# A change to a kernel

A Trainium2 kernel in raw Bass. Each change is traced through the code before it is run; then its result is given, and at the end why.

## The inputs

From the reference program:

~~~python
D_MODEL = 1024
BATCH = 1
SEQ = 512
DEPTH = 1
CHUNK = 64
SUB_CHUNK = 16
HG_DK = 128
HG_HEADS = D_MODEL // HG_DK
HG_DV = D_MODEL // HG_HEADS
HG_FD = HG_HEADS * HG_DK
HG_DI = HG_HEADS * HG_DV
LB_TAIL_LOGIT = 2.0
GM_BLOCK = 128
GM_WIDTH = D_MODEL
GM_GROUPS = 8
GM_CG = GM_WIDTH // GM_GROUPS
D_FF = -(-8 * D_MODEL // (3 * 256)) * 256
IN_WIDTH = 2 * HG_FD + 2 * HG_DI + 2 * GM_WIDTH + 2 * D_MODEL
IN_SPLITS = (HG_FD, 2 * HG_FD, 2 * HG_FD + HG_DI, 2 * HG_FD + 2 * HG_DI,
             2 * HG_FD + 2 * HG_DI + GM_WIDTH, 2 * HG_FD + 2 * HG_DI + 2 * GM_WIDTH,
             2 * HG_FD + 2 * HG_DI + 2 * GM_WIDTH + D_MODEL)
DEEPNORM_ALPHA = (2.0 * DEPTH) ** 0.25
DEEPNORM_BETA = (8.0 * DEPTH) ** -0.25
LN_EPS = 1e-5
RMS_EPS = 1e-6
_first_inputs = first_inputs
_narrow_inputs = first_inputs
DEPTH_2 = 2
HEAD_DIM = 64
ATTN_Q_HEADS = 8
ATTN_KV_HEADS = 2
ATTN_GROUP = ATTN_Q_HEADS // ATTN_KV_HEADS
ATTN_WIDTH = ATTN_Q_HEADS * HEAD_DIM
WINDOW = 128
def setup_inputs(seed=0):
    out = dict(first_inputs(seed))
    for name, value in second_inputs(seed + 1).items():
        if name != "x":
            out[name + "_2"] = value
    return out
def setup_inputs(seed=0):
    import zlib
    import numpy as np
    out = dict(_drawn_inputs(seed))
    spreads = {}
    factors = {'norm1_g_2': 5.833,
     'attn_q_norm_g_2': 200.0,
     'attn_k_norm_g_2': 200.0,
     'attn_sinks_2': 64.0,
     'rwkv_w2_2': 64.0,
     'rwkv_a0_2': 8.0,
     'rwkv_k_k_2': 200.0,
     'rwkv_k_a_2': 8.0,
     'rwkv_lnx_g_2': 200.0,
     'rwkv_lnx_b_2': 200.0,
     'norm2_g_2': 29.341}
    for name, (base, spread) in spreads.items():
        noise = np.random.default_rng([zlib.crc32(name.encode()), seed]).standard_normal(out[name].shape)
        drawn = base * np.exp(spread * noise) if base else spread * noise
        out[name] = jnp.asarray(drawn.astype(out[name].dtype))
    for name, factor in factors.items():
        out[name] = (out[name] * factor).astype(out[name].dtype)
    return out
~~~

## The kernel

This version passes the check below. Parts that the changes do not touch are left out, as marked.

~~~python
from contextlib import ExitStack
import numpy as np
import concourse.bass as bass
from concourse import mybir
F32, F32R = mybir.dt.float32, mybir.dt.float32r
ALU, ACT, AX = mybir.AluOpType, mybir.ActivationFunctionType, mybir.AxisListType
P = 128
T = 512
D = 1024
DT = D // P
FF = 2816
FT = FF // P
LAYERS = 2
HEADS = 8
CHUNK = 64
NCH = T // CHUNK
SUB = 16
BLK = 128
NBLK = T // BLK
PAIRS = 4
ALPHA = 2.0 ** 0.25
RWKV_DECAY = float(np.exp(np.float32(-0.5)))
KB = 256
FILLS_1 = 32 + 16 + 4 * 8 + 8 + 44 + 24
FILLS_L = 16 + 32 + 4 + 12 + 4 + 4 + 8 + 44 + 24
LEAD = 4
FILLS = FILLS_1 + LAYERS * FILLS_L + LEAD
SQ_KB, ACC_KB = 88, 90
# ... lines 29 to 35 stand in the diff
FILL_AT = [k for k, x in enumerate(ORDER) if x == "F"]
ADA_AT = [k for k, x in enumerate(ORDER) if x == "A"]
ADA_FIRST = 16
ADA_LATER = 32
CHUNKS_1 = 32 + 16 + 4 * 8 + 8 + 44 + 8
CHUNKS_L = 16 + 32 + 8 + 12 + 8 + 8 + 8 + 44 + 8
def columns(sizes):
    at, out = 0, {}
    for name, n in sizes:
        out[name] = at
        at += n
    return out, at
CONST, N_CONST = columns([("ident", 128), ("ones", 128), ("blk1", 128), ("chunk_start", T), ("upper", 64), ("incl", 64),
                          ("lower0", 64), ("level", 6 * 64), ("eye64", 64), ("band", 256),
                          ("dup", 256), ("cd", 4), ("eps", 4)])
TABLE, N_TABLE = columns([("cos", T), ("sin", T), ("dmat", 8 * 128), ("xi", 4 * 128), ("zeta", 4 * 128), ("rot", 128)])
PAR1, N_PAR1 = columns([("c", 8), ("b_ada", 48), ("lb0", 8), ("lb1", 8), ("hg_w", 1), ("gm_w", 8), ("gm_b", 8),
                        ("b_gate", 16), ("ln1_w", 8), ("ln1_b", 8), ("ln2_w", 8), ("ln2_b", 8)])
PAR2, N_PAR2 = columns([("norm1", 8), ("norm2", 8), ("qg", 1), ("kg", 1), ("sinks", 8), ("mu", 14), ("w0", 4), ("a0", 4),
                        ("k_k", 4), ("k_a", 4), ("r_k", 4), ("ln_g", 4), ("ln_b", 4)])
MASKED = -1.0e30
HG = {"ks": 76, "state": 84, "val_t": 88, "kdec_t": 90, "qs": 32, "qi": 34, "kdec": 38, "o": 40, "rstd": 42, "k": 92, "lf": 96,
      "cum": 98, "e1": 100, "st": 104.5, "rows": 106.5}
COND_KB = 108.5
GATE_A_KB = (92, 94, 96, 100, 102, 98, 76, 78)
V_SUM_KB = 98
RP = {"rn": 0, "kk": 8, "kb": 10, "cs": 98, "ei": 84, "ex": 86, "e": 92, "rk": 94}
RC = {"rb0": 0, "rb1": 2, "kr0": 4, "kr1": 8, "n": 40, "m": 42, "q": 44, "u0": 46, "u1": 48, "us": 50, "w": 51,
      "b_t": 92, "k_t": 94, "v_t": 96, "state": 98, "el": 100}
SLOTS = 13
STEP_AT = {1: ("w", 0), 3: ("u", 0), 5: ("y", 0), 7: ("w", 1), 9: ("u", 1), 11: ("y", 1)}
AT = {"rs": 32, "vt": 34, "kd": 36, "kn": 12, "sc": 40, "q": 60, "qs": 104.5}
RQ, RK, RV, RG = 68, 76, 84, 52
RT_H = {"qr": 0, "kr": 2, "qx": 4, "kz": 6, "t1": 8, "t2": 10, "rs": 12, "kz_t": 14}
# ... lines 70 to 83 left out
SCAN = [3] * (SLOTS * NCH // 2) + [3, 3, 3, 3, 2, 2]
# ... lines 85 to 88 left out
def build(nc, dram, out, scratch):
    ctx = ExitStack()
    with ctx:
# ... lines 92 to 94 left out
        def sem(name):
            if name not in sems:
                sems[name] = ctx.enter_context(nc.semaphore(name))
            return sems[name]
# ... lines 99 to 114 left out
        arena = sb("arena", int(ARENA_KB * KB))
# ... lines 116 to 119 left out
        def A(kb, n=T, at=0):
            lo = int(kb * KB)
            if isinstance(at, int):
                return arena[:, lo + at:lo + at + n]
            return arena[:, bass.ds(lo + at, n)]
        def tile(t, n, at):
            return t[:, at:at + n] if isinstance(at, int) else t[:, bass.ds(at, n)]
        def C(name, n, at=0):
            return tile(con, n, CONST[name] + at)
# ... lines 129 to 132 left out
        def P2(l, name, at=0, n=1):
            return tile(par2, n, l * N_PAR2 + PAR2[name] + at)
        def bank(b, n=512, at=0):
            return psum[:, 512 * b + at:512 * b + at + n]
        def region(table):
            return lambda name, n, at=0: A(table[name], n, at)
        hg, rp, rc, at = (region(table) for table in (HG, RP, RC, AT))
# ... lines 140 to 150 left out
        def chunks(ap, c=CHUNK):
            return ap.rearrange("p (a c) -> p a c", c=c)
# ... lines 153 to 159 left out
        fill_done = sem("fill_done")
# ... lines 161 to 167 left out
        def _(sp):
# ... lines 169 to 200 left out
            for l in range(LAYERS):
                f0 = l * FILLS_L + FILLS_1
                entries(first, f0, ADA_LATER)
                for n, e in enumerate(Z_ORDER):
# ... lines 205 to 239 left out
        def _(pe):
# ... lines 241 to 396 left out
            def hgrn_head(h):
# ... lines 398 to 407 left out
                for cc in range(NCH // 2):
                    for s in range(4):
                        for c in (2 * cc, 2 * cc + 1):
                            ins = mm(bank(6, SUB, 64 * cc + SUB * s)[64 * (c % 2):64 * (c % 2) + 64],
                                     hg("ks", 64, (4 * c + s) * 64), hg("qs", SUB, c * CHUNK + s * SUB), start=True, stop=True)
# ... lines 413 to 415 left out
                for c in range(NCH - 1):
# ... lines 417 to 470 left out
            squares_sum(3)
            idle_products(9)
            first_two(88, 22, 0, lambda k: pe.wait_ge(sem("ln_x"), DT + k + 1))
            next_two(88, 22, 0)
            gemm(92, 23, 40)
            gemm2816(132, 33, FT)
            residual_sum(4)
            idle_products(5)
            squares_sum(4)
            idle_products(11)
            for l in range(LAYERS):
                f0, c0 = l * FILLS_L + FILLS_1, l * (CHUNKS_L // 4) + CHUNKS_1 // 4
                gemm_rms(f0, c0, 0, 24 * l, 2 * l, l)
                def z_fill(q):
                    j = q % 4
                    pe.wait_ge(lo_ready, f0 + q + 1)
                    pe.wait_ge(chunk_out[j], c0 + q // 4 + l * SKEW[j])
                    for k in range(DT):
                        ins = blocks(j, XH, XL, bank(j), [k], [k], k == 0, k == DT - 1)
                        if q == 15 and k < DT - 1:
                            ins.then_inc(half_done, 1)
                    ins.then_inc(fill_done, 1)
                def lora(of, rows, x, out):
                    for n in range(4):
                        if out:
                            pe.wait_ge(sem("rw_lev"), 12 * l + 4 * out - 4 + n + 1)
                        mm(bank(4 + n), A(88, 128, of + 128 * n)[rows], A(x)[rows], start=True, stop=True).then_inc(sem("rw_lora"), 1)
                for q in range(4, 16):
                    z_fill(q)
                    if q == 5:
                        pe.wait_ge(sem("rw_act"), 2 * l + 1)
                        pe.wait_ge(sem("lora_in"), 16 * l + 16)
                        lora(0, slice(0, 64), 40, 0)
                    elif q == 7:
# ... lines 505 to 511 stand in the diff
                        ins.then_inc(sem("rp_ss"), 1)
                emitted = [0]
                def fill(n):
                    for _ in range(n):
                        k, part = divmod(emitted[0], 8)
                        b, late = MID_BANK[k], k >= MID_FIRST
                        if part == 0:
                            pe.wait_ge(lo_ready, f0 + (20 if late else 16) + k + 1)
                            pe.wait_ge(chunk_out[b], c0 + l * SKEW[b] + (14 + (k - MID_FIRST) // 2 if late else 4 + k // 4))
                        if k == 0:
                            pe.wait_ge(sem("rms_x"), 24 * l + 8 + part + 1)
                        ins = blocks(k % 4, XH, XL, bank(b), [part], [part], part == 0, part == 7)
                        if part == 7:
                            ins.then_inc(fill_done, 1)
                        emitted[0] += 1
# ... lines 527 to 533 stand in the diff
                        r = slice(64 * h, 64 * h + 64)
                        ins = mm(bank(b, n, at)[r], left[r], right[r], start=first, stop=last)
                    return ins
                def a_of(c, p, n=64):
                    return A(60, n, 2 * T * p + c * 128)
                def r_of(c, p):
                    return A(60, 64, 2 * T * p + 64 + c * 128)
                def b_of(c, p):
                    return A(76, 64, T * p + 64 * c)
                def k_of(c, p):
                    return A(24, 64, T * p + 64 * c)
                def cell(name, e, p, n=64):
                    return rc(name, n, n * (PAIRS * e + p))
                two = [(e, p) for e in range(2) for p in range(PAIRS)]
                def product(b, left, right):
                    for e, p in two:
                        ins = by_head(b, 64 * (PAIRS * e + p), cell(left, e, p), cell(right, e, p))
                    return ins
                def invert(m, slot):
                    u = f"u{m % 2}"
                    if slot == 0:
                        if m:
                            pe.wait_ge(sem("ri_td"), l * 4 + m)
                        for e, p in two:
                            ins = by_head(6 + e, 128 * p, b_of(2 * m + e, p), a_of(2 * m + e, p, 128), 128)
                        ins.then_inc(sem("ri_s"), 1)
                    elif slot == 1:
                        pe.wait_ge(sem("ri_sd"), l * 4 + m + 1)
                        for e, p in two:
                            ins = by_head(6, 64 * (PAIRS * e + p), a_of(2 * m + e, p), b_of(2 * m + e, p))
                        ins.then_inc(sem("ri_n"), 1)
                    if slot in (1, 2):
                        e = slot - 1
                        if e:
                            pe.wait_ge(sem("ri_kd"), l * 8 + 2 * m + 1)
# ... lines 569 to 578 left out
                    elif slot in (3, 5, 7, 9, 11):
# ... lines 580 to 586 left out
                    elif slot == 12:
                        pe.wait_ge(sem("ri_ud"), l * 20 + 5 * m + 5)
                        if m:
                            pe.wait_ge(sem("rs_yd"), l * NCH + 2 * m)
# ... lines 591 to 594 left out
                def step(c, what):
                    m, e = divmod(c, 2)
                    n = l * NCH + c + 1
                    own, other = 4 + e, 5 - e
                    kr, rb, u = f"kr{m % 2}", f"rb{m % 2}", f"u{m % 2}"
                    at = lambda name, p: rc(name, 64, 64 * p)
                    if what == "w":
                        pe.wait_ge(sem("ri_td"), l * 4 + m + 1)
                        pe.wait_ge(sem("rs_st"), l * NCH + c + 1)
                        for p in range(PAIRS):
                            by_head(own, 64 * p, a_of(c, p), at("state", p), last=False)
                            ins = by_head(own, 64 * p, rc(kr, 64, 128 * (PAIRS * e + p)), cell("v_t", e, p), first=False)
                        ins.then_inc(sem("rs_w"), 1)
                    elif what == "u":
# ... lines 609 to 612 left out
                    else:
                        pe.wait_ge(sem("rs_ud"), n)
                        for p in range(PAIRS):
                            by_head(own, 64 * p, at("state", p), r_of(c, p), last=False)
                            by_head(own, 64 * p, at("us", p), cell(rb, e, p), first=False, last=False)
                            ins = by_head(own, 64 * p, cell("v_t", e, p), rc(kr, 64, 128 * (PAIRS * e + p) + 64), first=False)
                        ins.then_inc(sem("rs_y"), 1)
                        if c == NCH - 1:
# ... lines 621 to 627 left out
                pe.wait_ge(sem("rp_done"), l * PAIRS + PAIRS)
                for m in range(NCH // 2):
# ... lines 630 to 635 left out
                k = SLOTS * NCH // 2
                for c in (NCH - 2, NCH - 1):
# ... lines 638 to 641 left out
                pe.wait_ge(sem("rs_yd"), (l + 1) * NCH)
                for h in range(2):
                    for p in (2 * h, 2 * h + 1):
                        ins = mm(bank(4 + p), C("blk1", 128), A(84, T, p * T), start=True, stop=True)
                    ins.then_inc(sem("ro_m"), 1)
                fill(RO[0])
                for h in range(2):
                    pe.wait_ge(sem("ro_s"), 2 * l + h + 1)
                    for p in (2 * h, 2 * h + 1):
                        ins = mm(bank(4 + p), C("blk1", 128), A(44, T, p * T), start=True, stop=True)
# ... lines 652 to 655 left out
                mm(bank(4), C("blk1", 128), at("rs", T), start=True, stop=True).then_inc(sem("at_ss"), 1)
                transposes(5, lambda k: A(14, 128, 128 * k)).then_inc(sem("av_tr"), 1)
                fill(RO[2])
                def query_squares(p):
                    pe.wait_ge(sem("at_sq"), 5 * l + p + 2)
                    mm(bank(7), C("blk1", 128), at("rs", T), start=True, stop=True).then_inc(sem("at_ss"), 1)
# ... lines 662 to 679 left out
                def attend(p):
# ... lines 681 to 737 left out
                    mm(bank(2), C("blk1", 128), rt("kz_t", T), start=True, stop=True).then_inc(sem("rt_var"), 1)
# ... lines 739 to 749 left out
        def _(act):
# ... lines 751 to 786 left out
            def rms_hi(l, name, t):
                fn(XH[:, t * T:(t + 1) * T], H[:, t * T:(t + 1) * T], ACT.Identity, scale=P2(l, name, t)).then_inc(sem("rms_hi"), 1)
# ... lines 789 to 800 left out
            def ln_rstd(n, kb):
                act.wait_ge(sem("ln_var"), n + 1)
                rstd("ln", 5, 1.0 / D, 0, A(kb), "ln_rstd")
# ... lines 804 to 855 left out
            def take_hgrn(i, j, done):
                kb, func = ((0, ACT.Silu), (16, ACT.Silu), (44, ACT.Sigmoid), (60, ACT.Copy))[j]
                fn(A(kb, T, i * T), bank(j), func).then_inc(done, 1)
# ... lines 859 to 864 left out
            def exponentials(h):
# ... lines 866 to 870 left out
                ks = hg("ks", 2048).rearrange("p (c i s) -> p c i s", c=NCH, i=4)
# ... lines 872 to 893 left out
            def gelu(i):
                nc.scalar.drain()
                for kb in (60, 16):
                    fn(A(kb, 2 * T, 2 * i * T), A(kb, 2 * T, 2 * i * T), ACT.Gelu).then_inc(sem("gm_gelu"), 1)
# ... lines 898 to 1013 left out
                    rms_hi(0, "norm1", t)
            for q in range(4):
                fn(A(16, 2 * T, 2 * q * T), H[:, 2 * q * T:(2 * q + 2) * T], ACT.Square).then_inc(sem("ln_sq"), 1)
            for l in range(LAYERS):
                f0, c0 = l * FILLS_L + FILLS_1, l * (CHUNKS_L // 4) + CHUNKS_1 // 4
                ln_exp_tables()
                hi(f0, 0)
                rms_rstd(2 * l)
                act.dma_start(A(88, 1024), dram["lora"][bass.ds(l, 1)].rearrange("a p n -> (a p) n")).then_inc(sem("lora_in"), 16)
                act.preload_act_table(ACT.Sigmoid)
                for j in range(1, 4):
                    hi(f0, j)
                z_hi = lambda q: hi(f0 + q // 4 * 4, q % 4)
                act.wait_ge(sem("rw_mix"), 14 * l + 2)
                fn(A(40)[0:64], A(40)[0:64], ACT.Tanh)
                fn(A(42), A(42), ACT.Sigmoid).then_inc(sem("rw_act"), 1)
                def lora_out(kb, first, func, name=None):
                    for n in range(4):
                        act.wait_ge(sem("rw_lora"), 12 * l + first + n + 1)
                        bias = {"bias": P2(l, name, n)} if name else {}
                        fn(A(kb, T, n * T), bank(4 + n), func, **bias).then_inc(sem("rw_lev"), 1)
                def decays(p):
                    act.wait_ge(sem("rp_cs"), l * PAIRS + p + 1)
                    fn(rp("e", T), rp("cs", T), ACT.Exp, scale=-RWKV_DECAY)
                    fn(rp("ei", T), rp("cs", T), ACT.Exp, scale=RWKV_DECAY)
                    fn(rp("ex", T), rp("ex", T), ACT.Exp, scale=-RWKV_DECAY).then_inc(sem("rp_e"), 1)
                z_hi(4)
                z_hi(5)
                lora_out(76, 0, ACT.Sigmoid, "w0")
                z_hi(6)
                z_hi(7)
                lora_out(44, 4, ACT.Sigmoid, "a0")
                z_hi(8)
                z_hi(9)
# ... lines 1048 to 1065 stand in the diff
                    if t < DT - 1:
                        act.wait_ge(half_done, 19 * l + t + 1)
                    else:
                        act.wait_ge(fill_done, f0 + 16)
                    fn(XH[:, t * T:(t + 1) * T], A(U_KB[t]), ACT.Copy).then_inc(sem("rms_hi"), 1)
                z_hi(15)
                emitted, taken = [0], [0]
                def take(k):
                    f, b = f0 + (20 if k >= MID_FIRST else 16) + k, MID_BANK[k]
                    buffer = A(92, T, 7 * T) if k == MID - 1 else spill_buffer(k)
                    act.wait_ge(fill_done, f + 1)
                    if 3 < k < MID - 1:
                        act.wait_ge(spilled[k % 4], spill_done(l, k - 4))
                    fn(buffer, bank(b), ACT.Sigmoid if GATE_B <= k < GATE_A else ACT.Copy).then_inc(chunk_out[b], 1)
                    hi(f - k % 4, k % 4)
                    if k == MID - 1:
                        return
                    late = k >= MID_FIRST
                    act.wait_ge(chunk_out[b], c0 + l * SKEW[b] + (15 + (k - MID_FIRST) // 2 if late else 5 + k // 4))
                    act.dma_start(scratch[k], buffer).then_inc(spilled[k % 4], 16)
                def takes(n):
                    emitted[0] += n
                    while 8 * (taken[0] + 1) <= emitted[0]:
                        take(taken[0])
                        taken[0] += 1
                takes(PREP[0])
                for p in range(1, PAIRS):
                    decays(p)
                    takes(PREP[p])
                act.preload_act_table(ACT.Sigmoid)
                def step(c, what):
                    n = l * NCH + c + 1
                    own = 4 + c % 2
                    if what == "w":
                        act.wait_ge(sem("rs_w"), n)
                        fn(rc("w", 256), bank(own, 256), ACT.Copy).then_inc(sem("rs_wd"), 1)
                    elif what == "u":
                        act.wait_ge(sem("rs_u"), n)
                        fn(rc("us", 256), bank(own, 256, 256), ACT.Copy).then_inc(sem("rs_ud"), 1)
                    else:
                        act.wait_ge(sem("rs_y"), n)
                        fn(A(84, 4 * T).rearrange("p (a t) -> p a t", a=PAIRS)[:, :, c * CHUNK:c * CHUNK + CHUNK],
                           chunks(bank(own, 256)), ACT.Copy).then_inc(sem("rs_yd"), 1)
                for m in range(NCH // 2):
                    for slot in range(SLOTS):
# ... lines 1111 to 1113 left out
                        if slot == SLOTS - 1:
                            act.wait_ge(sem("ri_t"), l * 4 + m + 1)
                            fn(rc("b_t", T), bank(6), ACT.Copy)
                            fn(rc("k_t", T), bank(7), ACT.Copy)
                            fn(rc("v_t", T), bank(5), ACT.Copy).then_inc(sem("ri_td"), 1)
                        k = SLOTS * m + slot
                        takes(SCAN[k - 1] if k else PREP[-1])
                k = SLOTS * NCH // 2
                for c in (NCH - 2, NCH - 1):
# ... lines 1123 to 1132 left out
                act.wait_ge(sem("rs_y"), l * NCH + NCH)
# ... lines 1134 to 1137 left out
                two_pairs = lambda kb, h: A(kb, 2 * T, 2 * h * T)
# ... lines 1139 to 1184 left out
                def attend(p):
# ... lines 1186 to 1190 left out
                    for hh in range(2):
# ... lines 1192 to 1197 left out
                        fn(small[:, s + 12:s + 16], small[:, s:s + 4], ACT.Exp, bias=P2(l, "sinks", 2 * p + hh)).then_inc(sem("at_p"), 1)
# ... lines 1199 to 1227 left out
                gate = lambda kb, q: fn(A(kb, 2 * T, 2 * q * T), A(kb, 2 * T, 2 * q * T), ACT.Sigmoid).then_inc(sem("gate_s"), 1)
# ... lines 1229 to 1249 left out
        def _(dve):
            tt, ts, stt, cp = nc.vector.tensor_tensor, nc.vector.tensor_scalar, nc.vector.scalar_tensor_tensor, nc.vector.tensor_copy
            def drain():
                nc.vector.drain()
# ... lines 1254 to 1258 left out
            def centred(n, mean):
                dve.wait_ge(sem("ln_sum"), mean)
                for q in range(4):
                    stt(chunks(A(0, 2 * T, 2 * q * T), T), bc(bank(4), 2), -1.0 / D, chunks(Ht(2 * q, 2), T), ALU.mult, ALU.add)\
# ... lines 1263 to 1277 left out
            def residual(f, step, gate, weighted=False):
                for t in range(DT):
                    h = Ht(t, 1)
                    dve.wait_ge(fill_done, f + step * (t + 1))
                    ins = stt(h, bank(t % 4), mod[:, gate + t:gate + t + 1], h, ALU.mult, ALU.add)
# ... lines 1283 to 1288 left out
                    if t == DT - 1:
                        cp(small[:, 48:49], small[:, 48:49]).then_inc(sem("acc"), 1)
                    if weighted:
                        w = lbt[:, 8 + t:9 + t]
                        if t == 0:
                            ins = ts(A(WSUM_KB), h, w, None, ALU.mult)
                        else:
                            ins = stt(A(WSUM_KB), h, w, A(WSUM_KB), ALU.mult, ALU.add)
                        if t == DT - 1:
                            ins.then_inc(sem("acc"), 1)
            def rms_lo(l, name, n0, t):
                dve.wait_ge(sem("rms_hi"), n0 + t + 1)
                s = slice(t * T, (t + 1) * T)
                stt(XL[:, s], Ht(t, 1), P2(l, name, t), XH[:, s].bitcast(F32), ALU.mult, ALU.subtract).then_inc(sem("rms_x"), 1)
# ... lines 1303 to 1348 left out
            ts(lbs[:, 8:16], lbs[:, 0:8], -1.0, 1.0, ALU.mult, ALU.add)
            drain()
            ts(lbt[:, 0:8], lbs[:, 8:16], -1.0, None, ALU.mult)
# ... lines 1352 to 1354 left out
            cp(A(COND_KB, 256).rearrange("p (k c) -> p k c", c=32)[:, :, 0], cond[:]).then_inc(sem("cond"), 1)
            ts(lbt[:, 8:16], P1("ln1_w", 0, 8), 1.0 / D, None, ALU.mult)
# ... lines 1357 to 1359 left out
            ts(lbt[:, 24:25], lbt[:, 24:25], -1.0 / D / D, None, ALU.mult)
            ts(lbt[:, 25:26], lbt[:, 25:26], 1.0 / D, None, ALU.mult)
            drain()
            ts(lbt[:, 16:24], P1("ln1_b", 0, 8), lbt[:, 25:26], None, ALU.subtract)
            centred(0, 1)
            dve.wait_ge(sem("ln_rstd"), 1)
            for q in range(4):
                x = chunks(A(0, 2 * T, 2 * q * T), T)
                tt(x, x, bc(A(RSTD_KB), 2), ALU.mult)
            for k in range(4):
# ... lines 1370 to 1374 left out
                ts(mod[:, 4 * k:4 * k + 4], mod[:, 4 * k:4 * k + 4], 1.0, None, ALU.add)
                drain()
                t0 = 4 * (k - 2)
                for t in range(t0, t0 + 4):
                    ts(A(16, T, t * T), A(0, T, t * T), mod[:, 8 + t:9 + t], mod[:, t:t + 1], ALU.mult, ALU.add).then_inc(sem("ln_u"), 1)
# ... lines 1380 to 1382 left out
            ts(H[:], H[:], ALPHA, None, ALU.mult)
# ... lines 1384 to 1386 left out
            def ks_part(s):
                return hg("ks", 2048).rearrange("p (c i s) -> p c i s", c=NCH, i=4)[:, :, s, :SUB * (s + 1)]
            def sums(h):
                dve.wait_ge(sem("hg_lf"), h + 1)
                nc.vector.tensor_tensor_scan(hg("cum", T), C("chunk_start", T), hg("lf", T), 0.0, ALU.mult, ALU.add)
                drain()
                tt(hg("lf", T), hg("cum", T), hg("lf", T), ALU.subtract)
                drain()
            def exponents(h):
                ref = chunks(hg("lf", T), SUB)[:, :, 0]
                tt(chunks(hg("qs", T), SUB), chunks(hg("cum", T), SUB), each(ref, SUB), ALU.subtract)
                last = chunks(hg("cum", T))[:, :, CHUNK - 1]
                tt(chunks(hg("kdec", T)), each(last, CHUNK), chunks(hg("cum", T)), ALU.subtract).then_inc(sem("hg_ex"), 1)
                for s in range(4):
                    n = SUB * (s + 1)
                    ins = tt(ks_part(s), each(chunks(hg("lf", T))[:, :, SUB * s], n), chunks(hg("cum", T))[:, :, :n], ALU.subtract)
                ins.then_inc(sem("hg_ex"), 1)
            def operands(h):
                buf = h % 2 * T
                q, k = A(0, T, h * T), hg("k", T, buf)
                dve.wait_ge(sem("hg_exp"), 2 * h + 1)
                tt(hg("qs", T), hg("qs", T), q, ALU.mult)
                tt(hg("kdec", T), hg("kdec", T), k, ALU.mult)
                tt(hg("qi", T, buf), hg("e1", T, buf), q, ALU.mult).then_inc(sem("hg_q"), 1)
                dve.wait_ge(sem("hg_exp"), 2 * h + 2)
                for s in range(4):
                    ins = tt(ks_part(s), ks_part(s), chunks(k)[:, :, :SUB * (s + 1)], ALU.mult)
                ins.then_inc(sem("hg_q"), 1)
# ... lines 1415 to 1420 left out
            def hgrn_head(h):
                buf = h % 2 * T
                if h < HEADS - 1:
                    sums(h + 1)
# ... lines 1425 to 1429 left out
                for p0 in (0, 64):
                    r = slice(p0, p0 + 64)
                    ins = tt(chunks(hg("st", T), 128)[r, :, p0:p0 + 64], chunks(bank(6, 256))[r], bc(C("incl", 64)[r], 4), ALU.mult)
# ... lines 1433 to 1438 left out
                for c in range(NCH - 1):
                    e = hg("e1", T, buf)[:, c * CHUNK + CHUNK - 1:c * CHUNK + CHUNK]
                    ins = stt(hg("state", 128, 128 * c + 128), hg("state", 128, 128 * c), e, bank(4 if c % 2 else 7, 128, 128 * (c // 2)), ALU.mult, ALU.add)
                    if c < NCH - 2:
                        drain()
                ins.then_inc(sem("hg_s"), 1)
                if h < HEADS - 1:
                    operands(h + 1)
# ... lines 1447 to 1455 left out
                stt(hg("o", T), bank(5), P1("hg_w"), A(16, T, h * T), ALU.mult, ALU.mult).then_inc(sem("hg_og"), 1)
            dve.wait_ge(sem("const_in"), 80)
            sums(0)
# ... lines 1459 to 1461 left out
            operands(0)
# ... lines 1463 to 1474 left out
            for q in range(4):
                xc = chunks(A(60, 2 * T, 2 * q * T), T)
                stt(xc, bc(bank(4), 2), -1.0 / D, xc, ALU.mult, ALU.add).then_inc(sem("ln_xc"), 1)
# ... lines 1478 to 1480 left out
            ts(mod[:, 32:40], mod[:, 32:40], 1.0, None, ALU.add)
            dve.wait_ge(sem("const_in"), 112)
            nc.vector.memset(chunks(A(32, 1024), 128)[64:128, :, 0:64], 0.0).then_inc(sem("gm_mask"), 1)
# ... lines 1484 to 1497 left out
            for g in range(8):
                dve.wait_ge(sem("gm_sv"), g + 1)
                tt(chunks(A(40), 128), chunks(bank(5 + 2 * (g % 2)), 128), bc(A(36, 128, g * 128), 4), ALU.add)
# ... lines 1501 to 1530 left out
            cp(mean, bank(6))
            drain()
            stt(mean, bank(4), lbt[:, 24:25], mean, ALU.mult, ALU.add)
            drain()
            for t in range(DT):
                stt(A(Q_KB, T, t * T), A(0, T, t * T), P1("ln1_w", t), mean, ALU.mult, ALU.subtract)
            drain()
            dve.wait_ge(sem("ln_rstd"), 3)
            for q in range(4):
                x = chunks(A(Q_KB, 2 * T, 2 * q * T), T)
                tt(x, x, bc(r0, 2), ALU.mult).then_inc(sem("ln_xc"), 1)
            tt(mean, mean, r0, ALU.mult)
            dve.wait_ge(sem("ln_rstd"), 4)
            for t in range(DT):
                stt(A(0, T, t * T), A(Q_KB, T, t * T), lbt[:, 16 + t:17 + t], r1, ALU.add, ALU.mult).then_inc(sem("ln_u"), 1)
                if t:
                    low(DT, t - 1)
            low(DT, DT - 1)
            for t in range(DT):
                stt(Ht(t, 1), A(Q_KB, T, t * T), P1("ln1_b", t), mean, ALU.add, ALU.add)
            drain()
            ts(H[:], H[:], ALPHA, None, ALU.mult)
            ffn(88, 22, 0)
            residual(132, 3, 40)
            centred(4, 5)
            dve.wait_ge(sem("ln_rstd"), 5)
            for q in range(4):
                x = chunks(A(0, 2 * T, 2 * q * T), T)
                tt(x, x, bc(A(RSTD_KB), 2), ALU.mult).then_inc(sem("ln_u"), 1)
            for t in range(DT):
                rms_lo(0, "norm1", 0, t)
            for h in range(2):
                dve.wait_ge(sem("ln_sq"), 20 + 2 * h + 2)
                tt(A(16 + 8 * h, 2 * T), A(16 + 8 * h, 2 * T), A(20 + 8 * h, 2 * T), ALU.add)
            drain()
            tt(A(16, 2 * T), A(16, 2 * T), A(24, 2 * T), ALU.add)
            drain()
            tt(A(ACC_KB), A(16), A(16, T, T), ALU.add).then_inc(sem("acc"), 1)
            for l in range(LAYERS):
                f0, c0 = l * FILLS_L + FILLS_1, l * (CHUNKS_L // 4) + CHUNKS_1 // 4
                def take(q, j, f):
                    dve.wait_ge(fill_done, f)
                    tt(A(12, T, Z_ORDER[q] * T), bank(j), A(R_KB), ALU.mult).then_inc(chunk_out[j], 1)
# ... lines 1574 to 1580 stand in the diff
                    drain()
                    stt(z, d, P2(l, "mu", t), z, ALU.mult, ALU.add).then_inc(sem("rw_mix"), 1)
# ... lines 1583 to 1590 stand in the diff
                    nc.vector.tensor_tensor_scan(rp("cs", T), C("chunk_start", T), SG, 0.0, ALU.mult, ALU.add)
                    drain()
                    tt(rp("ex", T), rp("cs", T), SG, ALU.subtract).then_inc(sem("rp_cs"), 1)
                for q in range(4, 12):
                    take(q, q % 4, f0 + q + 1)
                    normed(q - 4)
# ... lines 1597 to 1645 stand in the diff
                    return chunks(bank(b), 128)
                def invert(m, slot):
                    u, rb, kr = f"u{m % 2}", f"rb{m % 2}", f"kr{m % 2}"
                    if slot == 0:
                        dve.wait_ge(sem("ri_s"), l * 4 + m + 1)
                        for e in range(2):
                            tt(chunks(rc(u, 256, 256 * e)), half(6 + e)[:, :, 0:64], bc(C("level", 64), PAIRS), ALU.mult)
                            ins = tt(chunks(rc(rb, 256, 256 * e)), half(6 + e)[:, :, 64:128], bc(C("incl", 64), PAIRS), ALU.mult)
                        ins.then_inc(sem("ri_sd"), 1)
                        drain()
                        tt(chunks(rc(u, 512)), chunks(rc(u, 512)), bc(C("eye64", 64), 2 * PAIRS), ALU.add)
                    elif slot == 1:
                        dve.wait_ge(sem("ri_n"), l * 4 + m + 1)
                        tt(chunks(rc("m", 512)), chunks(bank(6)), bc(C("lower0", 64), 2 * PAIRS), ALU.mult)
                        cp(rc("n", 512), bank(6))
                        drain()
                        tt(chunks(rc("m", 512)), chunks(rc("m", 512)), bc(C("eye64", 64), 2 * PAIRS), ALU.add).then_inc(sem("ri_nd"), 1)
                    if slot in (1, 2):
                        e = slot - 1
                        dve.wait_ge(sem("ri_k"), l * 8 + 2 * m + e + 1)
                        tt(chunks(rc(kr, 512, 512 * e), 128), half(7), bc(C("upper", 128), PAIRS), ALU.mult).then_inc(sem("ri_kd"), 1)
                    if slot in (2, 4, 6, 8, 10):
                        v = slot // 2
                        dve.wait_ge(sem("ri_q"), l * 20 + 5 * m + v)
                        tt(chunks(rc("q", 512)), chunks(bank(6)), bc(C("level", 64, 64 * v), 2 * PAIRS), ALU.mult).then_inc(sem("ri_qd"), 1)
                    elif slot in (3, 5, 7, 9, 11):
                        v = slot // 2
                        if v < 5:
                            dve.wait_ge(sem("ri_u"), l * 20 + 5 * m + v)
                            tt(rc("m", 512), rc("m", 512), bank(7), ALU.add).then_inc(sem("ri_md"), 1)
                        else:
                            dve.wait_ge(sem("ri_u"), l * 20 + 5 * m + v)
                        tt(rc(u, 512), rc(u, 512), bank(6), ALU.add).then_inc(sem("ri_ud"), 1)
                def step(c):
                    dve.wait_ge(sem("rs_n"), l * (NCH - 1) + c + 1)
                    tt(rc("state", 256), rc("state", 256), bank(5 - c % 2, 256), ALU.add)
                    drain()
                    el = chunks(rc("el", 32), 8)[:, :, c:c + 1].broadcast_to([P, PAIRS, 64])
                    tt(chunks(rc("state", 256)), chunks(rc("state", 256)), el, ALU.mult).then_inc(sem("rs_st"), 1)
                for m in range(NCH // 2):
# ... lines 1686 to 1691 left out
                step(NCH - 2)
                two_pairs = lambda kb, h: A(kb, 2 * T, 2 * h * T)
                for h in range(2):
                    dve.wait_ge(sem("ro_m"), 2 * l + h + 1)
                    stt(two_pairs(92, h), bank(4 + 2 * h, 2 * T), -1.0 / 64, two_pairs(84, h), ALU.mult, ALU.add).then_inc(sem("ro_c"), 1)
                for h in range(2):
                    y = two_pairs(92, h)
                    dve.wait_ge(sem("ro_r"), 2 * l + h + 1)
                    for p in (2 * h, 2 * h + 1):
                        stt(A(92, T, p * T), A(92, T, p * T), P2(l, "ln_g", p), A(24, T, p * T), ALU.mult, ALU.mult)
                    drain()
                    for p in (2 * h, 2 * h + 1):
                        stt(A(92, T, p * T), A(92, T, p * T), P2(l, "ln_b", p), A(16, T, p * T), ALU.add, ALU.add)
# ... lines 1705 to 1711 left out
                stt(at("kn", T), A(12), P2(l, "kg"), at("rs", T), ALU.mult, ALU.mult).then_inc(sem("ak_n"), 1)
# ... lines 1713 to 1731 left out
                def operands(p):
                    n = l * PAIRS + p
                    q, k = A(RQ, T, p * T), A(RK, T, p * T)
                    dve.wait_ge(sem("at_rs"), 5 * l + p + 2)
                    stt(at("qs", T), at("q", T, p * T), P2(l, "qg"), at("rs", T), ALU.mult, ALU.mult).then_inc(sem("at_q"), 1)
                    drain()
                    dve.wait_ge(sem("rt_rot"), n + 1)
                    tt(rt("t1", T), bank(5), TB("sin", T), ALU.mult)
                    stt(rt("t2", T), bank(6), 0.125, TB("sin", T), ALU.mult, ALU.mult).then_inc(sem("rt_t"), 1)
                    tt(rt("qr", T), q, TB("cos", T), ALU.mult)
                    stt(rt("kr", T), k, 0.125, TB("cos", T), ALU.mult, ALU.mult)
                    drain()
                    tt(rt("qr", T), rt("qr", T), rt("t1", T), ALU.add)
                    tt(rt("kr", T), rt("kr", T), rt("t2", T), ALU.add)
                    drain()
                    tt(chunks(rt("kz", T), 128), chunks(rt("kr", T), 128), bc(TB("zeta", 128, 128 * p), 4), ALU.mult)
                    if p:
                        dve.wait_ge(sem("rt_o"), n)
                    tt(chunks(rt("qx", T), 128), chunks(rt("qr", T), 128), bc(TB("xi", 128, 128 * p), 4), ALU.mult).then_inc(sem("rt_qk"), 1)
                def attend(p):
                    n = l * PAIRS + p
                    dve.wait_ge(sem("at_sc"), n + 1)
                    for hh in range(2):
                        s, sc = 24 * hh, lambda w, a=0: at("sc", w, 1024 * hh + a)
                        nc.vector.memset(sc(128), MASKED)
                        stt(sc(128, 128), bank(4 + 2 * hh, 128, 128), 0.125, C("band", 128, 128), ALU.mult, ALU.add)
                        stt(chunks(sc(768, 256), 256), chunks(bank(4 + 2 * hh, 768, 256), 256), 0.125, bc(C("band", 256), 3), ALU.mult, ALU.add)
                        drain()
                        nc.vector.reduce_max(small[:, s + 4:s + 8], chunks(sc(1024), 256), AX.X)
                        drain()
                        ts(small[:, s:s + 4], small[:, s + 4:s + 8], P2(l, "sinks", 2 * p + hh), -1.0, ALU.max, ALU.mult).then_inc(sem("at_m"), 1)
                    dve.wait_ge(sem("rt_sc"), n + 1)
                    for hh in range(2):
                        ins = tt(chunks(rt("st", T, T * hh), 128), chunks(bank(2 + hh), 128), bc(TB("dmat", 128, 128 * (2 * p + hh)), 4), ALU.mult)
                    ins.then_inc(sem("rt_st"), 1)
                    for hh in range(2):
# ... lines 1768 to 1773 left out
                        pb = chunks(at("sc", 1024, 1024 * hh), 256)
                        tt(pb, pb, each(small[:, s + 20:s + 24], 256), ALU.mult).then_inc(sem("at_pn"), 1)
                    dve.wait_ge(sem("rt_kv"), n + 1)
                    tt(chunks(rt("t1", 384), 128), chunks(bank(2, 384), 128), bc(C("blk1", 128), 3), ALU.mult)
                    drain()
                    for b in range(NBLK - 1):
                        ins = stt(rt("state", 128, 128 * b + 128), rt("state", 128, 128 * b), C("cd", 1, p), rt("t1", 128, 128 * b), ALU.mult, ALU.add)
# ... lines 1781 to 1789 left out
                operands(0)
                for p in range(PAIRS):
                    attend(p)
                    if p < PAIRS - 1:
                        operands(p + 1)
# ... lines 1795 to 1816 left out
def shape_constants():
# ... lines 1818 to 1824 left out
    put("blk1", (r[:, None] // 64 == r[None, :] // 64))
    put("chunk_start", np.broadcast_to(np.arange(T)[None] % CHUNK != 0, (P, T)))
# ... lines 1827 to 1833 left out
    key = np.arange(2 * BLK)
    seen = (key[None] > r[:, None]) & (key[None] <= r[:, None] + BLK)
# ... lines 1836 to 1858 left out
def kernel(**inputs):
# ... lines 1860 to 1895 left out
    parts = {"F": list(fills[FILLS_HG:]), "A": list(ada)}
# ... lines 1897 to 1904 left out
    par2 = np.concatenate([np.concatenate(
        [columns_of(a["norm1_g_2"][l]), columns_of(a["norm2_g_2"][l]), twice(a["attn_q_norm_g_2"][l]), twice(a["attn_k_norm_g_2"][l]),
         np.broadcast_to(a["attn_sinks_2"][l][None], (P, HEADS)), columns_of(a["rwkv_shift_mu_2"][l])]
        + [columns_of(a[f"rwkv_{n}_2"][l].reshape(-1)) for n in ("w0", "a0", "k_k", "k_a", "r_k", "lnx_g", "lnx_b")], axis=1)
# ... lines 1909 to 1926 left out
~~~

## The check

Each version is built for the chip and then run in the instruction-level simulator with its race detector on. The run must end, and the outputs must be finite and agree with the reference within bounds. A version can fail by a data race, a semaphore race, a deadlock, NaN or inf, wrong values, a read of memory that it has not written, or a refusal by the build. The simulator fills memory that was never written with NaN and refuses most reads of bytes that still belong to an earlier tile.

## Change 1, to the kernel above

~~~diff
--- before.py
+++ after.py
@@ -29,7 +29,7 @@
 ROW_KB = 36
 Q_KB, WSUM_KB, MEAN_KB, RSTD_KB, RSTD2_KB = 36, 52, 54, 34, 56
 R_KB, U_KB = 94, (68, 70, 72, 74, 101, 103, 105, 107)
-Z_ORDER = [14, 15] + list(range(14))
+Z_ORDER = [14, 15, 6, 7, 8, 9, 2, 3, 4, 5, 0, 1, 10, 11, 12, 13]
 MIX_HI, MIX_LO = (16, 17, 18, 19, 20, 21, 0, 1), range(8, 16)
 FILLS_HG = 34
 ORDER = "FAAFAAFAAFAA"
@@ -505,7 +505,7 @@
                         lora(0, slice(64, 128), 40, 1)
                     elif q == 9:
                         lora(512, slice(0, 128), 42, 2)
-                    elif q == 13:
+                    elif q == 11:
                         pe.wait_ge(sem("rw_act"), 2 * l + 2)
                         for p in range(PAIRS):
                             ins = mm(bank(4 + p), C("blk1", 128), rp("rn", T, p * T), start=True, stop=True)
@@ -527,7 +527,7 @@
                 fill(PREP[0])
                 for p in range(PAIRS):
                     pe.wait_ge(sem("rp_rk"), 4 * l + p + 1)
-                    mm(bank(4 + p), C("blk1", 128), rp("rk", T, p % 2 * T), start=True, stop=True).then_inc(sem("rp_bn"), 1)
+                    mm(bank(4 + p), C("blk1", 128), rp("rk", T, (p + 1) % 2 * T), start=True, stop=True).then_inc(sem("rp_bn"), 1)
                     fill(PREP[1 + p])
                 def by_head(b, at, left, right, n=64, first=True, last=True):
                     for h in range(2):
@@ -1048,18 +1048,18 @@
                 ln_exp_tables()
                 lora_out(52, 8, ACT.Copy)
                 z_hi(10)
-                decays(0)
-                z_hi(11)
-                act.wait_ge(sem("rw_mix"), 14 * l + 10)
+                act.wait_ge(sem("rw_mix"), 14 * l + 6)
                 for p in range(PAIRS):
                     ins = fn(rp("rn", T, p * T), A(24, T, p * T), ACT.Square, scale=P2(l, "k_k", p))
                 ins.then_inc(sem("rw_act"), 1)
-                z_hi(12)
-                z_hi(13)
+                decays(0)
+                z_hi(11)
                 act.wait_ge(sem("rp_mx"), l + 1)
                 fn(rp("rn", 4 * T), rp("rn", 4 * T), ACT.Ln)
                 nc.scalar.drain()
                 fn(rp("rn", 4 * T), rp("rn", 4 * T), ACT.Exp, scale=-0.5).then_inc(sem("rp_rn"), 1)
+                z_hi(12)
+                z_hi(13)
                 z_hi(14)
                 for t in range(DT):
                     act.wait_ge(sem("rms_u"), 8 * l + t + 1)
@@ -1574,7 +1574,9 @@
                 def normed(t):
                     stt(A(U_KB[t]), Ht(t, 1), P2(l, "norm1", t), A(R_KB), ALU.mult, ALU.mult).then_inc(sem("rms_u"), 1)
                 def shift(t, j):
-                    z, d = A(16, T, t * T), A(60, T, j * T)
+                    if t < 0:
+                        return
+                    z, d = A(16, T, t * T), A(64, T, j % 2 * T)
                     drain()
                     tt(d[:, 1:T], z[:, 0:T - 1], z[:, 1:T], ALU.subtract)
                     ts(d[:, 0:1], z[:, 0:1], -1.0, None, ALU.mult)
@@ -1583,8 +1585,7 @@
                 dve.wait_ge(sem("rms_rstd"), 2 * l + 1)
                 for q in range(4):
                     take(q, q, f0 + q + 1)
-                    if q < 2:
-                        shift(Z_ORDER[q] - 2, q)
+                    shift(Z_ORDER[q] - 2, q)
                 def sums(p):
                     SG = A(76, T, p * T)
                     dve.wait_ge(sem("rw_lev"), 12 * l + p + 1)
@@ -1597,49 +1598,55 @@
                     shift(Z_ORDER[q] - 2, q % 4)
                     if q == 9:
                         sums(0)
+                def bonus(p):
+                    dve.wait_ge(sem("rp_bn"), l * PAIRS + p + 1)
+                    tt(A(16, T, p * T), bank(4 + p), A(32, T, p * T), ALU.mult).then_inc(sem("rp_done"), 1)
+                def key(p):
+                    K, AA = A(24, T, p * T), A(44, T, p * T)
+                    dve.wait_ge(sem("rw_lev"), 12 * l + 4 + p + 1)
+                    ts(rp("kb", T), AA, -1.0, P2(l, "k_a", p), ALU.add, ALU.mult)
+                    drain()
+                    stt(rp("kb", T), rp("kb", T), 1.0, K, ALU.add, ALU.mult)
+                    drain()
+                    stt(rp("rk", T, (p + 1) % 2 * T), A(16, T, p * T), P2(l, "r_k", p), rp("kb", T), ALU.mult, ALU.mult)\
+                        .then_inc(sem("rp_rk"), 1)
+                def operands(p):
+                    R, K = A(16, T, p * T), A(24, T, p * T)
+                    SG, AA = A(76, T, p * T), A(44, T, p * T)
+                    dve.wait_ge(sem("rp_rn"), l + 1)
+                    stt(rp("kk", T), K, P2(l, "k_k", p), rp("rn", T, p * T), ALU.mult, ALU.mult)
+                    drain()
+                    tt(AA, rp("kk", T), AA, ALU.mult)
+                    ar = A(60, 2 * T, p * 2 * T).rearrange("p (c k t) -> p c k t", c=NCH, k=2)
+                    dve.wait_ge(sem("rp_e"), l * PAIRS + p + 1)
+                    stt(ar[:, :, 0, :], chunks(rp("kk", T)), -1.0, chunks(rp("ex", T)), ALU.mult, ALU.mult)
+                    tt(ar[:, :, 1, :], chunks(R), chunks(rp("e", T)), ALU.mult)
+                    cp(rc("el", 8, 8 * p), chunks(rp("e", T))[:, :, CHUNK - 1])
+                    drain()
+                    tt(SG, AA, rp("ei", T), ALU.mult)
+                    tt(K, rp("kb", T), rp("ei", T), ALU.mult)
+                    drain()
+                dve.wait_ge(sem("rp_ss"), l + 1)
+                ts(rp("rn", 4 * T), bank(4, 4 * T), 1e-24, None, ALU.max).then_inc(sem("rp_mx"), 1)
                 for q in range(12, 15):
                     take(q, q % 4, f0 + q + 1)
                     shift(Z_ORDER[q] - 2, q % 4)
-                dve.wait_ge(sem("rp_ss"), l + 1)
-                ts(rp("rn", 4 * T), bank(4, 4 * T), 1e-24, None, ALU.max).then_inc(sem("rp_mx"), 1)
+                    if q == 12:
+                        key(0)
+                    elif q == 13:
+                        operands(0)
                 for t in range(DT):
                     dve.wait_ge(sem("rms_hi"), 24 * l + 8 + t + 1)
                     s = slice(t * T, (t + 1) * T)
                     lo(XL[:, s], A(U_KB[t]), XH[:, s]).then_inc(sem("rms_x"), 1)
                 take(15, 3, f0 + 16)
                 shift(Z_ORDER[15] - 2, 3)
-                def bonus(p):
-                    dve.wait_ge(sem("rp_bn"), l * PAIRS + p + 1)
-                    tt(A(16, T, p * T), bank(4 + p), A(32, T, p * T), ALU.mult).then_inc(sem("rp_done"), 1)
                 drain()
-                for p in range(PAIRS):
-                    n = l * PAIRS + p + 1
-                    R, K = A(16, T, p * T), A(24, T, p * T)
-                    SG, AA = A(76, T, p * T), A(44, T, p * T)
-                    rk = rp("rk", T, p % 2 * T)
-                    if p:
-                        sums(p)
-                    dve.wait_ge(sem("rw_lev"), 12 * l + 4 + p + 1)
-                    ts(rp("kb", T), AA, -1.0, P2(l, "k_a", p), ALU.add, ALU.mult)
-                    drain()
-                    stt(rp("kb", T), rp("kb", T), 1.0, K, ALU.add, ALU.mult)
-                    drain()
-                    stt(rk, R, P2(l, "r_k", p), rp("kb", T), ALU.mult, ALU.mult).then_inc(sem("rp_rk"), 1)
-                    dve.wait_ge(sem("rp_rn"), l + 1)
-                    stt(rp("kk", T), K, P2(l, "k_k", p), rp("rn", T, p * T), ALU.mult, ALU.mult)
-                    drain()
-                    tt(AA, rp("kk", T), AA, ALU.mult)
-                    ar = A(60, 2 * T, p * 2 * T).rearrange("p (c k t) -> p c k t", c=NCH, k=2)
-                    dve.wait_ge(sem("rp_e"), n)
-                    stt(ar[:, :, 0, :], chunks(rp("kk", T)), -1.0, chunks(rp("ex", T)), ALU.mult, ALU.mult)
-                    tt(ar[:, :, 1, :], chunks(R), chunks(rp("e", T)), ALU.mult)
-                    cp(rc("el", 8, 8 * p), chunks(rp("e", T))[:, :, CHUNK - 1])
-                    drain()
-                    tt(SG, AA, rp("ei", T), ALU.mult)
-                    tt(K, rp("kb", T), rp("ei", T), ALU.mult)
-                    drain()
-                    if p:
-                        bonus(p - 1)
+                for p in range(1, PAIRS):
+                    sums(p)
+                    key(p)
+                    operands(p)
+                    bonus(p - 1)
                 bonus(PAIRS - 1)
                 nc.vector.memset(rc("state", 256), 0.0).then_inc(sem("rs_st"), 1)
                 def half(b):
~~~

### Trace

1. Hunks in order.
- `Z_ORDER` becomes `[14,15,6,7,8,9,2,3,4,5,0,1,10,11,12,13]`. It drives the weight order on `sp` and the destinations of `take` on the Vector queue.
- PE: the `blk1` product over `rn` (banks 4..7, `rp_ss`) moves from q 13 to q 11.
- PE: `rk` is read at buffer `(p + 1) % 2`.
- ACT: the squares wait `rw_mix` 14l+6 and run before `decays(0)`. The Ln/Exp for `rp_rn` run before `z_hi(12)`.
- DVE: `shift` returns for t < 0, and its temporary becomes `A(64, T, j % 2 * T)`.
- DVE: shifts run for q 0..3 too.
- DVE: the pair loop is split into `key`, `operands` and `bonus`. The `rp_mx` clamp precedes q 12, `key(0)` follows q 12, and `operands(0)` follows q 13.

2. Destinations. `take` writes `A(12, T, Z_ORDER[q] * T)`, which is KB 12 + 2Z. q 0,1 give 40,42. q 2..5 give 24..30 (K). q 6..9 give 16..22 (R). q 10,11 give 12,14. q 12..15 give 32..38 (V). `shift` with t = Z-2 addresses 16+2t, the same tile. For Z = 0,1, t is -2 and -1, and the new return skips them. The old code also left those unshifted. Each shift reads only its own tile, so there is no order between z tiles.

3. Does `rw_mix` count right? It reaches 2 after q 1, 6 after q 5, 10 after q 9, stays 10 through q 11, and reaches 14 at q 15. The tanh wait (14l+2) still covers tiles 40,42. The square reads `A(24, T, p * T)`, KB 24..30, and 6 increments are exactly two lora tiles plus four K tiles. For l = 1 the base is 14, and the layer adds 14. That closes.

4. Do the weights follow the order? `for n, e in enumerate(Z_ORDER)` is printed on `sp`, but its body is left out. The printed header carries the permutation, and nothing printed has a fixed position per column.

5. Early landing on KB 24 and 26 (q 2,3). In layer 0 the Vector queue read 24..31 in the square sums. `acc` then leads to the squares sum and to the `rms_rstd` wait that precedes q 0. Those reads are behind that chain.

6. The temporary of the shifts. It occupies 64..67: j even gives 64, j odd gives 66. q 0 writes 64, q 1 writes 66, q 2 writes 64 again. The q 0 multiply-add read 64 earlier on the same queue, and `drain()` at the head of q 1's and q 2's shifts lies between. A `drain()` also lies before the reading `stt`. At q 12, 13, 14, 15 the buffers are 64, 66, 64, 66. `U_KB` starts at 68, so there is no overlap.

7. Skipped drains at q 10 and 11: `take`, `normed`, return. `normed` reads H and `R_KB`, not the taken tile. The next read of the norm tiles on the Vector queue comes in `lo`, after many drains and a wait on `rms_hi`. Closed.

8. PE at q 11. `pe.wait_ge(sem("rw_act"), 2 * l + 2)` needs ACT past `lora_out(52, 8)`, `z_hi(10)` and `rw_mix` 6. The lora product at q 9 was already issued. The body of `hi` is left out, but its use in `take(k)` (after `fill_done` f+1, `hi(f - k % 4, k % 4)`) indicates that `z_hi(q)` follows fill q and supplies fill q+4. `z_hi(10)` then needs fill 10, issued before. Mixing at q 5 needs fill 5. There is no cycle here. Banks 4..7 still held lora 2, but ACT evacuates them before the squares in program order, and ACT is a strict FIFO per the Trainium skill's TensorE page.

9. DVE clamp before q 12. It waits `rp_ss` l+1, set after z_fill(11). DVE has already released banks through `take(11)`, and `sums(0)` at q 9 needs only `rw_lev` 12l+1. ACT runs squares, then `decays(0)` (waits `rp_cs` from q 9), then `z_hi(11)` (fill 11), then `rp_mx`. PE's z_fill(12..14) need `z_hi(8..10)`, all earlier, and z_fill(15) needs `z_hi(11)`, which does not wait on `rp_mx`. The clamp overwrites `rn` after PE read it, since `rp_ss` sits on the last product and matmuls complete in order. No deadlock appears.

10. `key(0)` at q 12. It reads AA at 44 after `rw_lev` 12l+5, K at 24 and R at 16, mixed by q 9 with drains since. It writes `kb` at 10..11, below tile 12. Would `rk` destroy the inverse norm? `R_KB` is 94, still needed by `take(13..15)`. `(0 + 1) % 2` gives 96, so 94 survives. The lora weights are `A(88, 1024)`, KB 88..91, clear of 96. PE reads the same parity.

11. `rk` reuse. p = 1 writes 94 after `take(15)` and a drain. p = 2 writes 96 after `bonus(0)` waited `rp_bn` 4l+1. p = 3 writes 94 after `bonus(1)` waited 4l+2. Each earlier PE read is complete.

12. `operands(0)` at q 13. It waits `rp_rn` l+1. ACT reaches that through z_hi(11) and `rp_mx`, both independent of take 13, and z_hi(12) and later follow it. It also waits `rp_e` 4l+1, satisfied by `decays(0)`. Writes: `kk` 8..9, AA 44..45, `ar` at 60..63 (2T floats, 4 KB), `el` at 100, SG 76..77, K(0) 24..25. Does `ar` hit the shift temporary still used at q 14 and 15? 60..63 against 64..67: no. Does `el` hit 101? Eight floats at 100: no. K(0)'s raw squares were consumed before `rp_ss`.

13. Later pairs. `ar` for p = 1 uses 64..67 after shift 15 and the drain. p = 2,3 use 68..75, whose norm tiles were read by ACT before `rms_hi` and by DVE's `lo`. The wait on `rms_hi` 24l+16 has passed.

14. Shared `cs`, `ex`, `e`, `ei`. `sums(1)` overwrites `cs` and `ex` after `operands(0)` waited `rp_e`, so ACT has read `cs`. DVE's own `ex` reads end before its closing drain. ACT's `decays(1)` waits `rp_cs`, incremented after those reads. `bonus(p - 1)` still follows `operands(p)`, and R(p) is intact until its own bonus. V at 32 is mixed before any bonus.

15. PE's bonus product into bank 4 may now find `rp_rk` raised early. Bank 4's clamp read precedes `key(0)` on DVE, so the increment implies that read finished. Middle fills before it are unchanged and still wait `rms_x`.

16. Names. `operands` and `sums` were already rebound inside the layer loop. The new `operands` is defined before q 12 each trip, and the attention one is defined afterwards. `key`, `bonus` and `operands` precede their calls. Operations keep their forms and their memories.

17. Weighing. No fault follows from the printed lines. The riskiest new access is the early work inside the z loop: `rk` beside `R_KB`, closed by `(p + 1) % 2 * T`, and `ar` beside the temporary, closed by `A(64, T, j % 2 * T)`. What remains open is the left-out use of `Z_ORDER` on `sp` and the `hi` body. A pass is forecast.

Verdict before the run: it passes the check (chance of passing: 88 in 100).

### Result

The version passed the check.

## Why change 1 passed

A near version failed with a data race:

~~~text
RaceCondition: Single-core race (core 0)
READ(arena) without proper synchronization with prior op WRITE(arena) which is DVE instruction #550, but this READ is only synchronized with DVE instructions through #549.
Prior Instruction I-17601 : DVE TensorScalarPtr out=[dt.float32@arena_set+24064:[[28032, 128], [1, 512]]] in=[dt.float32@arena_set+4096:[[28032, 128], [1, 512]], dt.float32@par2_set+56:[[136, 128], [1, 1]], dt.float32@arena_set+2560:[[28032, 128], [1, 512]]] op0=AluOpType.mult reverse0=False op1=AluOpType.mult reverse1=False apply_transpose=False is_tensor_scalar_addr=False is_scalar_tensor_tensor=True is_tensor_tensor_scan=False negate_second_output=False  update:S[rp_rk]++1
[cut]
~~~

From that version to this one:

~~~diff
--- before.py
+++ after.py
@@ -528,5 +528,5 @@
                 for p in range(PAIRS):
                     pe.wait_ge(sem("rp_rk"), 4 * l + p + 1)
-                    mm(bank(4 + p), C("blk1", 128), rp("rk", T, p % 2 * T), start=True, stop=True).then_inc(sem("rp_bn"), 1)
+                    mm(bank(4 + p), C("blk1", 128), rp("rk", T, (p + 1) % 2 * T), start=True, stop=True).then_inc(sem("rp_bn"), 1)
                     fill(PREP[1 + p])
                 def by_head(b, at, left, right, n=64, first=True, last=True):
@@ -1609,5 +1609,5 @@
                     stt(rp("kb", T), rp("kb", T), 1.0, K, ALU.add, ALU.mult)
                     drain()
-                    stt(rp("rk", T, p % 2 * T), A(16, T, p * T), P2(l, "r_k", p), rp("kb", T), ALU.mult, ALU.mult)\
+                    stt(rp("rk", T, (p + 1) % 2 * T), A(16, T, p * T), P2(l, "r_k", p), rp("kb", T), ALU.mult, ALU.mult)\
                         .then_inc(sem("rp_rk"), 1)
                 def operands(p):
~~~

The easiest break was the early `key(0)`. It now runs after `take(12)`, while `take(13)`, `take(14)` and `take(15)` still multiply by `A(R_KB)`, at 94. The `rk` buffers are 94 and 96. With `(p + 1) % 2 * T`, pair 0 writes 96, and 94 is first written by `key(1)`, after `take(15)` and a `drain()`. The PE line uses the same parity, so it reads the buffer just written.

The near version used `p % 2 * T` in both lines. Its message names a DVE write at arena offset 24064, which is 94 × 256, with inputs at 4096 (16 × 256) and 2560 (10 × 256) and an increment of `rp_rk`: this is `key(0)` writing over the inverse norm. The reader is cut. It is likely `take(13)` on the same engine, because no `drain()` stands between that write and its read; the PE reader waits on `rp_rk`. A drain alone would have ordered the pair yet left the scale overwritten (not run).

The unchanged kernel used `p % 2` safely because its pair loop began after `take(15)` and a `drain()`. The rule is that a same-engine read after a write needs an ordering; it comes from the message and from the Trainium skill's VectorE page. That 94 is still live comes from the code.

On a chip. No chip run of this version is shown, and a pass in the simulator leaves that open.

The trace in hindsight. The forecast was right. Step 10 decided it: pair 0 goes to 96 and `R_KB` at 94 survives for takes 13 to 15. Step 11 closed the later reuse of both buffers.

Steps 4, 8, 9 and 12 lean on left-out lines: the `sp` body behind `Z_ORDER`, and the body of `hi`, whose role was inferred. Step 5 argued only layer 0 for the early landing on 24 and 26. The pass settles these doubts for the simulator only. Step 10 asked about overwriting the norm but did not mention the missing `drain()` before `take(13)`, which makes the near version a race as well as a wrong value.

To carry over. When a block is moved earlier on a queue, list every buffer it writes and find the last read of each old tenant; with alternating buffers, check which parity lands on the tenant still live and that writer and reader on both engines use the same parity.
